# A change to a kernel

A Trainium2 kernel in raw Bass. Each change is traced through the code before it is run; then its result is given, and at the end why.

## The inputs

From the reference program:

~~~python
D_MODEL = 1024
BATCH = 1
SEQ = 2048
DEPTH = 1
ATTN_HEADS = 16
ATTN_KV_HEADS = 4
ATTN_HEAD_DIM = 64
ATTN_WIDTH = ATTN_HEADS * ATTN_HEAD_DIM
KV_WIDTH = ATTN_KV_HEADS * ATTN_HEAD_DIM
WINDOW = 128
ATTN_BLOCK = 128
ROPE_THETA = 10000.0
REC_HEADS = 8
REC_KEY_DIM = 128
REC_VAL_DIM = 128
REC_KEY_WIDTH = REC_HEADS * REC_KEY_DIM
REC_WIDTH = REC_HEADS * REC_VAL_DIM
REC_CHUNK = 64
EPS = 1e-6
D_MIX = ATTN_WIDTH + REC_WIDTH
IN_SPLITS = (ATTN_WIDTH, KV_WIDTH, KV_WIDTH, ATTN_WIDTH,
             REC_KEY_WIDTH, REC_KEY_WIDTH, REC_WIDTH, REC_WIDTH)
IN_WIDTH = sum(IN_SPLITS)
kernel_name = "hymba_swa_sink_hgrn2_adaln"
_drawn_inputs = setup_inputs
def setup_inputs(seed: int = 0) -> dict:
    key = jax.random.key(seed)
    ks = jax.random.split(key, 16)
    f32 = jnp.float32
    x = jax.random.normal(ks[0], (BATCH, SEQ, D_MODEL), f32)
    c = jax.random.normal(ks[1], (BATCH, D_MODEL), f32)
    positions = jnp.broadcast_to(jnp.arange(SEQ, dtype=jnp.int32), (BATCH, SEQ))
    norm_w = 1.0 + 0.02 * jax.random.normal(ks[2], (DEPTH, D_MODEL), f32)
    w_ada = jax.random.normal(ks[3], (DEPTH, D_MODEL, 3 * D_MODEL), f32) * D_MODEL ** -0.5
    b_ada = 0.02 * jax.random.normal(ks[4], (DEPTH, 3 * D_MODEL), f32)
    w_in = jax.random.normal(ks[5], (DEPTH, D_MODEL, IN_WIDTH), f32) * D_MODEL ** -0.5
    q_norm_w = 1.0 + 0.02 * jax.random.normal(ks[6], (DEPTH, ATTN_HEAD_DIM), f32)
    k_norm_w = 1.0 + 0.02 * jax.random.normal(ks[7], (DEPTH, ATTN_HEAD_DIM), f32)
    sinks = 0.5 * jax.random.normal(ks[8], (DEPTH, ATTN_HEADS), f32)
    rec_norm_w = 1.0 + 0.02 * jax.random.normal(ks[9], (DEPTH, REC_VAL_DIM), f32)
    lower_bounds = 0.1 * jax.random.normal(ks[10], (DEPTH + 1, REC_KEY_WIDTH), f32)
    w_out = jax.random.normal(ks[11], (DEPTH, D_MIX, D_MODEL), f32) * D_MIX ** -0.5
    return {"x": x, "c": c, "positions": positions, "norm_w": norm_w,
            "w_ada": w_ada, "b_ada": b_ada, "w_in": w_in, "q_norm_w": q_norm_w,
            "k_norm_w": k_norm_w, "sinks": sinks, "rec_norm_w": rec_norm_w,
            "lower_bounds": lower_bounds, "w_out": w_out}
def setup_inputs(seed=0):
    import zlib
    import numpy as np
    out = dict(_drawn_inputs(seed))
    spreads = {}
    factors = {'norm_w': 3.718, 'q_norm_w': 8.0, 'k_norm_w': 8.0, 'sinks': 200.0, 'rec_norm_w': 21.308}
    for name, (base, spread) in spreads.items():
        noise = np.random.default_rng([zlib.crc32(name.encode()), seed]).standard_normal(out[name].shape)
        drawn = base * np.exp(spread * noise) if base else spread * noise
        out[name] = __import__('jax').numpy.asarray(drawn.astype(out[name].dtype))
    for name, factor in factors.items():
        out[name] = (out[name] * factor).astype(out[name].dtype)
    return out
~~~

## The kernel

This version passes the check below. Parts that the changes do not touch are left out, as marked.

~~~python
from contextlib import ExitStack
import numpy as np
import concourse.bass as bass
from concourse import mybir
F32 = mybir.dt.float32
F32R = mybir.dt.float32r
I32 = mybir.dt.int32
ALU = mybir.AluOpType
ACT = mybir.ActivationFunctionType
AX_X = mybir.AxisListType.X
P = 128
D = 1024
KT = D // P
KH = KT // 2
SEQ = 2048
SEGS = 2
SEG = SEQ // SEGS
NBLK = SEG // P
HEADS, GROUPS, HD = 16, 4, 64
# ... lines 20 to 22 left out
RHEADS, RK = 8, 128
QUAD = 512
QUADS = SEG // QUAD
QB = QUAD // P
CH = 64
NCH = QUAD // CH
# ... lines 29 to 32 left out
HALF = 512
# ... lines 34 to 46 left out
GU = 2
GQ = KH * HALF
PRODS = 7
RING = 8
REC_T = RHEADS * QUADS
# ... lines 52 to 57 left out
AT_S = 2 * KT * SEG * 4
AT_RAW = AT_S + 3 * 2 * GQ * 4
AT_W = AT_RAW + 4 * GQ * 4
# ... lines 61 to 65 left out
def hybrid_layer(nc, x, cT, pos, norm_w, w_ada, b_cols, b_gate, w_in, qk_w, sinks, rec_w, lbT, w_out,
                 ident_d, masks_d, causal_d, freq_d, out, mixed_T, mixed, nat, x_T_d, a21_d, carry_k, carry_v):
    with ExitStack() as ctx:
        def sem(name):
            return ctx.enter_context(nc.semaphore(name))
        bank = [ctx.enter_context(nc.psum_tensor(f"bank{i}", [P, 512], F32)) for i in range(8)]
# ... lines 72 to 92 left out
        def place(at, name, shape, dt=F32):
            with ExitStack() as room:
                if at:
                    room.enter_context(nc.sbuf_tensor(f"{name}_below", [P, at // 4], F32))
                return room.enter_context(nc.sbuf_tensor(name, shape, dt))
        def row(at, *tensors):
            made = []
            for name, shape, dt in tensors:
                made.append(place(at, name, shape, dt))
                at += 4 * int(np.prod(shape[1:]))
            return made, at
        h_lo = place(0, "h_lo", [P, KT, SEG], F32R)
# ... lines 105 to 117 stand in the diff
        for i in range(2):
            at = AT_W + i * 2 * GQ * 4
# ... lines 120 to 127 stand in the diff
        w_hi = [place(AT_S, "w_hi0", [P, REG[0]], F32R), place(AT_S + 2 * 2 * GQ * 4, "w_hi1", [P, REG[1]], F32R)]
        w_lo = [place(AT_S + REG[0] * 4, "w_lo0", [P, REG[0]], F32R),
                place(AT_S + 2 * 2 * GQ * 4 + REG[1] * 4, "w_lo1", [P, REG[1]], F32R)]
        raw = [place(AT_RAW, "raw0", [P, REG[0]]), place(AT_RAW1, "raw1", [P, REG[1]])]
        rot = place(AT_ROT, "rot", [P, NBLK, 2, 2, HD])
        ang, turns, cosv, sinv = row(AT_RAW + REG[0] * 4, *((n, [P, NBLK, HD // 2], F32)
# ... lines 134 to 137 left out
        (wa_sum0, wa_sum1, c_bc, ones, diag_junk, mod_cols, b_col, norm_s, c_in, c_th, lb_in, lb_t), at = row(
            AT_W + 2 * GQ * 4, ("wa_sum0", [P, HALF], F32), ("wa_sum1", [P, HALF], F32), ("c_bc", [P, KT, P], F32),
            ("ones", [P, P], F32), ("diag_junk", [P, 4, P], F32), ("mod_cols", [P, 2 * KT], F32),
            ("b_col", [P, 2 * KT], F32), ("norm_s", [P, KT], F32), ("c_in", [P, KT], F32), ("c_th", [P, KT], F32),
            ("lb_in", [P, 2, RHEADS], F32), ("lb_t", [P, 4, RHEADS], F32))
# ... lines 143 to 158 left out
        made, at = row(AT_W, *sizes)
# ... lines 160 to 170 left out
        (chunk_keep, f_r, k_f, b_cum), at = row(AT_RAW + 2 * GQ * 4, *((n, [P, QUAD], F32) for n in
                                                                      ("chunk_keep", "f_r", "k_f", "b_cum")))
# ... lines 173 to 181 stand in the diff
            *((n, [P, QB, RK], F32) for n in ("a_T", "r_mix0", "r_mix1", "o_sq")))
        assert at <= AT_END - D * 4
        (xt0, xt1, o_ss, o_var, o_rinv), at = row(
            AT_ROT, ("xt0", [P, KH, P], F32), ("xt1", [P, KH, P], F32), ("o_ss", [P, 8], F32), ("o_var", [P, 8], F32),
            ("o_rinv", [P, 8], F32))
        (x_half, g_ones, ga_sum), at = row(at, ("x_half", [P, 8], F32), ("g_ones", [P, P], F32),
# ... lines 188 to 198 left out
        at = 2 * FT * D * 4
        (m_cols1, m_rows1, m_y), at = row(at, ("m_cols1", [P, ATT_F, P], F32), ("m_rows1", [P, RHEADS * RK], F32),
                                          ("m_y", [P, D], F32))
        assert at <= AT_W
        (m_cols0, m_rows0, m_hi0, m_hi1, m_lo0, m_lo1, xo0, xo1), at = row(
            AT_W, ("m_cols0", [P, ATT_F, P], F32), ("m_rows0", [P, RHEADS * RK], F32), ("m_hi0", [P, FT, P], F32R),
            ("m_hi1", [P, FT, P], F32R), ("m_lo0", [P, FT, P], F32R), ("m_lo1", [P, FT, P], F32R), ("xo0", [P, D], F32),
            ("xo1", [P, D], F32))
# ... lines 207 to 222 left out
        t1_ok, t2_ok, t3_ok, t4_ok = sem("t1_ok"), sem("t2_ok"), sem("t3_ok"), sem("t4_ok")
        xq_in = [sem(f"xq_in{q}") for q in range(3)]
        hmod_a, hmod_v = sem("hmod_a"), sem("hmod_v")
        hhi_ok, hop_ok = sem("hhi_ok"), sem("hop_ok")
        sums_ok = sem("sums_ok")
        a21_out, a21_in = sem("a21_out"), sem("a21_in")
        blk_ok = sem("blk_ok")
        p1_ok, comb_ok = sem("p1_ok"), sem("comb_ok")
        c11_ok = sem("c11_ok")
        nat_u2, nat_u3 = sem("nat_u2"), sem("nat_u3")
# ... lines 233 to 257 left out
        ak_ok, at_ok, knat_ok = sem("ak_ok"), sem("at_ok"), sem("knat_ok")
        u_ok, st_ok, o_ok = sem("u_ok"), sem("st_ok"), sem("o_ok")
# ... lines 260 to 279 left out
        def geq(eng, semaphore, v):
            if not isinstance(v, int) or v > 0:
                eng.wait_ge(semaphore, v)
# ... lines 283 to 300 left out
        def region(t, width):
            return t[:, 0:KT * width].rearrange("p (k n) -> p k n", k=KT)
# ... lines 303 to 309 stand in the diff
        X_STAGED = 16 * NBLK // 2
        def comb(n, kind, c):
            return 20 * n + kind[0] + kind[1] * c + 1
# ... lines 313 to 317 left out
        def w_use(s, r_index):
            return s * 8 + r_index
        block = ctx.enter_context(nc.Block())
        @block.sync
        def _(sp):
# ... lines 323 to 330 left out
            def load_quarter(n, q):
                at = ((n % GU) * 4 + q) * GQ
                sp.dma_start(g_raw[q][:].rearrange("p k n -> p (k n)"), w_in[:, at:at + GQ]).then_inc(raw_g[q], 16)
# ... lines 334 to 342 left out
            for dst, src in ((freq[:], freq_d), (pos_i[:], pos), (norm_s[:], norm_w), (b_col[:], b_cols),
                             (qk_wt[:], qk_w), (sink_bc[:], sinks), (rec_col[:], rec_w), (lb_in[:], lbT)):
                sp.dma_start(dst, src).then_inc(const_in, 16)
# ... lines 346 to 352 left out
            for dst, src in ((masks[:], masks_d), (causal[:], causal_d)):
                sp.dma_start(dst, src).then_inc(late_in, 16)
            def nat_out(tile, done, blk, h0):
                sp.dma_start(nat_b[blk, :, :, h0 * RK:(h0 + 2) * RK], tile[:].rearrange("p (a f) -> p a f", a=2)
                             ).then_inc(done, 16)
            def gemm_unit(s, u):
                n = s * GU + u
                b0, h0 = s * NBLK, 4 * u
                last = u == GU - 1
                if u == 0:
                    sp.wait_ge(hmod_a, s + 1)
                    sp.dma_start(a21_d[s], h_f[:, K1, T2]).then_inc(a21_out, 16)
# ... lines 365 to 368 left out
                if not last:
                    sp.wait_ge(wlo_ok, PRODS * n + 4)
                    load_quarter(n + 1, B11)
                    sp.wait_ge(wlo_ok, PRODS * n + 5)
                    load_quarter(n + 1, B12)
                else:
                    sp.wait_ge(wlo_ok, PRODS * n + 5)
                    load_att(0)
# ... lines 377 to 389 stand in the diff
                if not last:
                    sp.wait_ge(wlo_ok, PRODS * n + 7)
                    load_quarter(n + 1, B21)
                for c in range(4):
                    sp.wait_ge(comb_ok, comb(n, COMB_21, c))
                    nat_out(u3[c], nat_u3, b0 + 4 + c, h0)
            def gemm(s):
                for u in range(GU):
                    gemm_unit(s, u)
                done = (s + 1) * GU
                sp.wait_ge(nat_u2, 64 * done)
                sp.wait_ge(nat_u3, 128 * done)
                for c in range(3):
                    sp.wait_ge(nat_c[c], 16 * done * (2 if c == 0 else 1))
            def attention(s):
# ... lines 405 to 430 left out
                for r, fn in ((0, load_att), (1, load_att_b)):
                    sp.wait_ge(lo_ok[r], w_use(s, 0) * 2 + 2)
# ... lines 433 to 438 left out
                with sp.Fori(1, GROUPS - 1) as g:
                    for r, fn in ((0, load_att), (1, load_att_b)):
                        sp.wait_ge(lo_ok[r], g * 2 + (w_use(s, 0) * 2 + 2))
# ... lines 442 to 590 left out
        def _(pe):
# ... lines 592 to 611 left out
            def split_products(dst, pairs, first, last, **more):
                mm = None
                for m, (a, b) in enumerate(pairs):
                    mm = pe.matmul(dst, a, b, start=(first and m == 0), stop=(last and m == 2), **more)
                return mm
            def in_h(k0, t0):
                return lambda c, k: (h_hi[:, k0 + k, t0 + c * P:t0 + (c + 1) * P], h_lo[:, k0 + k, t0 + c * P:t0 + (c + 1) * P])
# ... lines 619 to 625 stand in the diff
                fresh = e not in (1, 5)
                if c == 0:
                    pe.wait_ge(wlo_ok, N + 1)
                    pe.wait_ge(hop_ok, (PRODS + 1) * s + e + 1)
                for k in range(KH):
                    ah, al = operand(c, k)
                    wh, wl = g_hi[N % 2][:, k, :], g_lo[N % 2][:, k, :]
                    mm = split_products(ring(n, at + c)[:, :], ((ah, wh), (ah, wl), (al, wh)), fresh and k == 0,
                                        k == KH - 1, skip_group_check=not fresh)
                mm.then_inc(blk_ok, 1)
# ... lines 636 to 642 stand in the diff
                    pe.wait_ge(x_ev_v, NBLK)
                elif s > 0:
                    done, count = ((fth_ok, 1), (qdec_ok, 1), (at_ok, QB), (knat_ok, 1))[c]
                    pe.wait_ge(done, count * s * REC_T)
                strassen(n, s, 0, c)
            def gemm_unit(s, u):
# ... lines 649 to 652 left out
                for c in range(4):
                    pe.wait_ge(p1_ok, 4 * n + c + 1)
                    strassen(n, s, 1, c)
                for c in range(4):
                    if u > 0:
                        pe.wait_ge(comb_ok, comb(n - 1, COMB_21, c))
# ... lines 659 to 664 left out
                for c in range(4):
                    pe.wait_ge(comb_ok, comb(n, COMB_U2, c))
                    strassen(n, s, 4, c)
                for c in range(4):
# ... lines 669 to 675 stand in the diff
                ah, al = h_hi[:, k, i * P:(i + 1) * P], h_lo[:, k, i * P:(i + 1) * P]
                return split_products(dst, ((ah, wh), (ah, wl), (al, wh)), k == 0, k == KT - 1)
            def project_cols(dst, r, c0, j, k):
                wh, wl = region(w_hi[r], 2 * RK)[:, k, c0:c0 + RK], region(w_lo[r], 2 * RK)[:, k, c0:c0 + RK]
                ah, al = h_hi[:, k, j * QUAD:(j + 1) * QUAD], h_lo[:, k, j * QUAD:(j + 1) * QUAD]
# ... lines 681 to 692 left out
            def project_f(s, h, j):
                r, use = unit_of(h)
                project(r, w_use(s, use), j == 0, lambda k: project_cols(bank[0][:, :], r, 0, j, k)).then_inc(rf_ok, 1)
            def project_q(s, h, j):
                r, use = unit_of(h)
                project(r, w_use(s, use), False, lambda k: project_cols(bank[1][:, :], r, RK, j, k)).then_inc(rq_ok, 1)
            def att_iter(s, g, i, first):
# ... lines 700 to 704 left out
                if head:
                    if first and i == NBLK // 2:
                        pe.wait_ge(hop_ok, (PRODS + 1) * (s + 1))
# ... lines 708 to 745 left out
                if one:
# ... lines 747 to 752 left out
                    for pair in range(0, GH, 2):
                        for m, (tq, tk) in enumerate(((qT_hi, kT_hi), (qT_hi, kT_lo), (qT_lo, kT_hi))):
                            for h in (pair, pair + 1):
                                lo = HD * (h % 2)
# ... lines 757 to 783 left out
            def outputs(T, t):
# ... lines 785 to 790 left out
                pe.wait_ge(st_ok, NCH * (T + 1))
# ... lines 792 to 797 left out
                mm.then_inc(o_ok, 1)
            def chunk_products(T, t):
# ... lines 800 to 809 left out
                mm.then_inc(ak_ok, 1)
            def chunk_states(s, T, t):
# ... lines 812 to 815 left out
                for c in range(NCH):
                    lo, q = CH * (c % 2), c // 2
# ... lines 818 to 820 left out
            def recurrence(s):
                for t in range(REC_T + 2):
# ... lines 823 to 839 left out
                    if t == REC_T and s + 1 < SEGS:
                        gemm_p1(s + 1, 0, 1)
                    if 1 <= t <= REC_T:
# ... lines 843 to 853 stand in the diff
                pe.wait_ge(comb_ok, 20 * GU * (s + 1))
                arrive(pe)
# ... lines 856 to 910 left out
        def _(act):
# ... lines 912 to 917 left out
            def copy_first(m):
                act.wait_ge(x_T, m + 1)
                act.activation(h_f[:, K1, tokens(m)], bank[2 + 2 * (m % 3)][:, :].rearrange("p (k t) -> p k t", k=KH),
                               ACT.Copy).then_inc(x_ev_a, 1)
# ... lines 922 to 928 left out
            act.activation(lb_t[:, 2:4, :], lb_t[:, 0:2, :], ACT.Exp).then_inc(pre_e, 1)
            def weights_hi(n, e):
# ... lines 931 to 948 stand in the diff
            def hi_a11(s):
                act.wait_ge(hmod_v, 3 * s + 1)
                hi(h_hi[:, K1, T1], a11_f[:])
            def hi_a12(s):
                act.wait_ge(hmod_v, 3 * s + 2)
                hi(h_hi[:, K2, T1], a12_f[:])
            def modulate_a21(s):
                if s > 0:
                    act.wait_ge(xq_in[2], 32)
                for k in range(KH):
# ... lines 959 to 979 stand in the diff
                    meet(act, next_phase(s - 1))
                for c in range(4):
# ... lines 982 to 989 stand in the diff
                    hi(s_hi[S4][:], s_f[S4][:])
                weights_hi(n, 5)
                if u == 0:
                    hi(h_hi[:, K2, T2], h_f[:, K2, T2])
                weights_hi(n, 6)
# ... lines 995 to 1005 stand in the diff
                size = size or REG[r]
                for half in (slice(0, size // 2), slice(size // 2, size)):
                    act.activation(w_hi[r][:, half], raw[r][:, half], ACT.Copy).then_inc(hi_ok[r], 1)
# ... lines 1009 to 1014 left out
            def att_iter(s, g, i, first):
# ... lines 1016 to 1028 left out
                if head:
# ... lines 1030 to 1036 left out
                    act.activation(vv[:, i + 1, :], bank[0][:, QW + HD:QKV], ACT.Copy).then_inc(v_read, 1)
                if one:
# ... lines 1039 to 1042 left out
                    act.activation(qT_hi[j % 2][:].rearrange("p a t -> p (a t)"), bank[4][:, 0:2 * P],
                                   ACT.Copy).then_inc(thi_ok, 1)
                    act.activation(kT_hi[:, j + 1, :], bank[4][:, 2 * P:3 * P], ACT.Copy).then_inc(thi_ok, 1)
# ... lines 1046 to 1060 left out
                if two:
# ... lines 1062 to 1065 left out
                    act.activation(pT[j % 2][:, 0:2, :, :].rearrange("p h a q -> p (h a q)"), bank[5][:, :],
                                   ACT.Copy).then_inc(pta_ok, 1)
# ... lines 1068 to 1079 left out
            def recurrence(s):
                for t in range(REC_T + 2):
# ... lines 1082 to 1094 left out
                    if t < REC_T:
                        act.wait_ge(rf_ok, T + 1)
                        geq(act, kout_ok, T)
                        geq(act, kinv_ok, T)
                        act.activation(k_f[:], bank[0][:, :], ACT.Tanh, scale=0.5).then_inc(fth_ok, 1)
                        act.wait_ge(fr_ok, T + 1)
                        act.activation(f_r[:], f_r[:], ACT.Ln, bias=head_par[:, h, 0:1]).then_inc(logf_ok, 1)
# ... lines 1102 to 1107 stand in the diff
                        act.wait_ge(rgs_ok, T if t <= REC_T else T - 1)
                        for q in range(QB):
# ... lines 1110 to 1119 left out
                    if s + 1 < SEGS:
                        if t in X_SQUARES:
                            geq(act, rgs_ok, T)
# ... lines 1123 to 1138 stand in the diff
                    gemm_unit(s, u)
                rotary_angles(s)
# ... lines 1141 to 1153 left out
            def m_rounded(n, b, first):
# ... lines 1155 to 1157 left out
                act.activation(m_hi[b][:, 0:ATT_F, :], m_cols[b][:], ACT.Copy).then_inc(mhi_ok, 1)
                for q in range(2):
                    act.wait_ge(mt_ok, n * 2 + (2 * b + q + 1))
                    at = ATT_F + 4 * q
                    act.activation(m_hi[b][:, at:at + 4, :].rearrange("p f t -> p (f t)"), bank[q][:, :],
                                   ACT.Copy).then_inc(mhi_ok, 1)
            for f in range(FT):
# ... lines 1165 to 1169 left out
                if f < ATT_F:
                    act.activation(wo_hi[:, f, :], wo_raw[:, f, :], ACT.Copy).then_inc(wohi_ok, 1)
# ... lines 1172 to 1178 left out
        def _(dve):
# ... lines 1180 to 1184 left out
            dve.scalar_tensor_tensor(c_act[:], c_th[:], 1.0, c_in[:], ALU.add, ALU.mult).then_inc(c_ready, 1)
# ... lines 1186 to 1206 left out
            dve.tensor_tensor(lb_t[:, 0:2, :], lb_in[:], lb_t[:, 2:3, :].to_broadcast([P, 2, RHEADS]),
                              ALU.subtract).then_inc(pre_v, 1)
            dve.tensor_copy(pos_f[:], pos_i[:]).then_inc(pre_v, 1)
            def mod_sum(t):
# ... lines 1211 to 1215 left out
                for k in range(1, KH):
                    dve.wait_ge(wa_sum_ok, KH * t + k)
                    dve.scalar_tensor_tensor(total, wa[t][:, k, :], c_act[:, k:k + 1], total,
                                             ALU.mult, ALU.add).then_inc(wa_sum_ok, 1)
# ... lines 1220 to 1229 left out
            dve.tensor_tensor(lb_t[:, 0, :], lb_t[:, 2, :], lb_t[:, 3, :], ALU.add).then_inc(pre_v, 1)
# ... lines 1231 to 1235 left out
            dve.tensor_scalar(head_par[:, :, 1], head_par[:, :, 0], -0.5, 0.5, ALU.mult, ALU.add).then_inc(pre_v, 1)
            dve.tensor_scalar(head_par[:, :, 2], head_par[:, :, 0], 0.5, -0.5, ALU.mult, ALU.add).then_inc(pre_v, 1)
# ... lines 1238 to 1247 left out
            dve.tensor_tensor(mod_b[:], mod_cols[:, 0:KT], b_col[:, 0:KT], ALU.add).then_inc(pre_v, 1)
            dve.tensor_tensor(mod_a[:], mod_cols[:, KT:2 * KT], b_col[:, KT:2 * KT], ALU.add).then_inc(pre_v, 1)
            dve.wait_ge(pre_v, 13)
# ... lines 1251 to 1258 stand in the diff
                dve.wait_ge(raw_g[B12], 16 * (n + 1))
# ... lines 1260 to 1266 stand in the diff
                dve.tensor_tensor(g_t2[N % 2][:], g_raw[B22][:], g_raw[B11][:], ALU.subtract).then_inc(t2_ok, 1)
            def weights_t3(n):
                dve.tensor_tensor(g_raw[B12][:], g_raw[B22][:], g_raw[B12][:], ALU.subtract).then_inc(t3_ok, 1)
            def weights_t4(n):
                dve.wait_ge(wlo_ok, PRODS * n + 2)
                dve.tensor_tensor(g_raw[B21][:], g_raw[B21][:], g_raw[B22][:], ALU.subtract).then_inc(t4_ok, 1)
                dve.wait_ge(t4_ok, 2 * n + 1)
                dve.tensor_tensor(g_raw[B21][:], g_raw[B21][:], g_raw[B11][:], ALU.add).then_inc(t4_ok, 1)
            def lo(dst, src, hi, at):
                dve.wait_ge(hhi_ok, at)
                dve.tensor_tensor(dst, src, hi.bitcast(F32), ALU.subtract).then_inc(hop_ok, 1)
# ... lines 1278 to 1291 left out
            def modulate_a22(s):
                if s > 0:
                    dve.wait_ge(xq_in[2], 32)
                modulate(lambda k: h_f[:, KH + k, T2], K2, T2)
            def lo_a11(s):
# ... lines 1297 to 1312 stand in the diff
                    half = slice(m * (size // 2), (m + 1) * (size // 2))
                    dve.wait_ge(hi_ok[r], w * 2 + (m + 1))
                    dve.tensor_tensor(w_lo[r][:, half], raw[r][:, half], w_hi[r][:, half].bitcast(F32),
                                      ALU.subtract).then_inc(lo_ok[r], 1)
            def gemm_unit(s, u):
                n, o0 = s * GU + u, s * (PRODS + 1)
# ... lines 1319 to 1348 stand in the diff
                    meet(dve, next_phase(s - 1))
                weights_lo(n, 5)
                for c in range(4):
# ... lines 1352 to 1376 stand in the diff
                for qk in range(2):
                    w1 = qk_wt[:, qk, 0:H2].unsqueeze(1).to_broadcast([P, NBLK, H2])
# ... lines 1379 to 1383 left out
            def att_iter(s, g, i, first):
# ... lines 1385 to 1389 left out
                if two:
                    j = (i - 2) % NBLK
                    waits = [(s_ok, n + (i - 1))]
                    if past >= 3:
                        waits.append((max_ok, n * 2 + 2 * (i - 2)))
                    if past >= 4:
                        waits.append((pt_ok, n + (i - 3)))
# ... lines 1397 to 1421 left out
                if two:
                    j = (i - 2) % NBLK
                    dve.wait_ge(exp_ok, n * (GH + 1) + (GH + 1) * (i - 1))
                    dve.tensor_tensor(den2, den[j % 2], sink_e[j % 2], ALU.add).then_inc(rden_ok, 1)
# ... lines 1426 to 1469 left out
            def gate_piece(t):
# ... lines 1471 to 1473 left out
                for k in range(KH):
# ... lines 1475 to 1477 left out
                    else:
                        dve.wait_ge(ga_ok, KH * t + k)
                        dve.scalar_tensor_tensor(ga_sum[:], wg[t % 2][:, k, :], c_act[:, kt:kt + 1], ga_sum[:],
                                                 ALU.mult, ALU.add).then_inc(ga_ok, 1)
            def gate_half(t):
# ... lines 1483 to 1485 left out
                dve.tensor_tensor(at, bank[6][:, :], at, ALU.add).then_inc(ga_done, 1)
            def carry_states(s, T, t):
                h, j, b = t // QUADS, t % QUADS, t % 2
                dve.wait_ge(u_ok, T + 1)
                for c in range(NCH):
                    src = state[:, h, :] if j == 0 and c == 0 else s_in[b][:, c, :]
# ... lines 1492 to 1502 left out
                    dve.scalar_tensor_tensor(dst, src, e_b[b][:, c * CH + CH - 1:c * CH + CH],
                                             bank[4 + c % 2][:, (c // 2) * P:(c // 2 + 1) * P],
                                             ALU.mult, ALU.add).then_inc(st_ok, 1)
            def recurrence(s):
# ... lines 1507 to 1510 left out
                if s + 1 == SEGS:
                    dve.memset(g_ones[:], 1.0)
                for t in range(REC_T + 2):
# ... lines 1514 to 1519 stand in the diff
                        dve.scalar_tensor_tensor(rg, o_sq[:].rearrange("p b f -> p (b f)"), 1.0, rg, ALU.add, ALU.mult
# ... lines 1521 to 1529 left out
                    if t < REC_T:
                        dve.wait_ge(fth_ok, T + 1)
                        geq(dve, bcum_ok, T)
                        dve.tensor_scalar(f_r[:], k_f[:], 1.0, head_par[:, h, 1:2], ALU.add, ALU.mult).then_inc(fr_ok, 1)
# ... lines 1534 to 1536 left out
                    if 1 <= t <= REC_T:
                        waits_alone(dve, (ak_ok, T), (o_ok, T - 1))
                        for q in range(QB):
                            dve.copy_predicated(a_T[:, q, :], causal[:], bank[2][:, tokens(q)]).then_inc(at_ok, 1)
                    if t < REC_T:
# ... lines 1542 to 1544 left out
                        dve.tensor_tensor_scan(b_cum[:], chunk_keep[:], f_r[:], 0.0, ALU.mult, ALU.add).then_inc(bcum_ok, 1)
# ... lines 1546 to 1562 left out
                    if t < REC_T:
                        dve.wait_ge(eb_ok, T + 1)
                        dve.wait_ge(rq_ok, T + 1)
                        geq(dve, o_ok, T - 1)
                        dve.tensor_tensor(q_dec[b][:], bank[1][:, :], e_b[b][:], ALU.mult).then_inc(qdec_ok, 1)
                    for half in x_halves(s, t)[1:]:
# ... lines 1569 to 1576 stand in the diff
            dve.wait_ge(x_ev_a, NBLK)
            dve.wait_ge(x_ev_v, NBLK)
            modulate_a11(0)
# ... lines 1580 to 1586 stand in the diff
                    gemm_unit(s, u)
                rotary_tables(s)
# ... lines 1589 to 1608 left out
            def m_rest(n, b):
                dve.wait_ge(mhi_ok, n * 3 + (3 * b + 1))
                dve.tensor_tensor(m_lo[b][:, 0:ATT_F, :], m_cols[b][:], m_hi[b][:, 0:ATT_F, :].bitcast(F32),
                                  ALU.subtract).then_inc(mlo_ok, 1)
                for q in range(2):
                    at = ATT_F + 4 * q
                    dve.wait_ge(mhi_ok, n * 3 + (3 * b + q + 2))
                    dve.tensor_tensor(m_lo[b][:, at:at + 4, :].rearrange("p f t -> p (f t)"), bank[q][:, :],
                                      m_hi[b][:, at:at + 4, :].rearrange("p f t -> p (f t)").bitcast(F32),
                                      ALU.subtract).then_inc(mlo_ok, 1)
            def finish_rows(n, b, first):
# ... lines 1620 to 1627 left out
                for c in range(2):
                    dve.wait_ge(ygate_ok, n * 2 + (2 * b + c + 1))
                    dve.tensor_tensor(xo[b][:, c * HALF:(c + 1) * HALF], xo[b][:, c * HALF:(c + 1) * HALF], y_tmp[c],
                                      ALU.add).then_inc(yout_ok, 1)
# ... lines 1632 to 1770 left out
    return np.eye(P, dtype=np.float32), masks, causal, sign
# ... lines 1772 to 1821 left out
~~~

## The check

Each version is built for the chip and then run in the instruction-level simulator with its race detector on. The run must end, and the outputs must be finite and agree with the reference within bounds. A version can fail by a data race, a semaphore race, a deadlock, NaN or inf, wrong values, a read of memory that it has not written, or a refusal by the build. The simulator fills memory that was never written with NaN and refuses most reads of bytes that still belong to an earlier tile. The race detector takes semaphore waits and drains, with what follows from them, as order. Queue order serves between TensorE's matmuls and transposes, except in the row-tile case below; on another engine it does not order a compute instruction's write after an earlier compute instruction's read, whatever the distance. It also counts as data races, when nothing orders them, two engines on one PSUM bank and 32-partition quadrant, reads included; two matmuls from different row tiles of one tiling mode into one bank and quadrant; and two Pool instructions in which different Q7 cores both read or both write the same 16 partitions, the cores being counted from each operand's start partition. A wait on an engine's compute instruction covers its earlier compute instructions. Most reads of SBUF or PSUM bytes last written under another tensor's name are refused, padding included.

## Change 1, to the kernel above

~~~diff
--- before.py
+++ after.py
@@ -105,13 +105,13 @@
         h_hi = place(KT * SEG * 4, "h_hi", [P, KT, SEG], F32R)
         h_f = place(0, "h_f", [P, KT, SEG])
         x_first = [place(KT * SEG * 4 + m * D * 4, f"x_first{m}", [P, KT, P]) for m in range(NBLK)]
-        S2, S1, S4 = range(3)
+        S4, S1, S2 = range(3)
         s_hi, s_lo, s_f = [], [], []
         for i in range(3):
             at = AT_S + i * 2 * GQ * 4
             s_hi.append(place(at, f"s_hi{i}", [P, KH, QUAD], F32R))
             s_lo.append(place(at + GQ * 4, f"s_lo{i}", [P, KH, QUAD], F32R))
-            s_f.append(place(at + GQ * 4, f"s_f{i}", [P, KH, QUAD]))
+            s_f.append(place(AT_S + 2 * 2 * GQ * 4 if i == S1 else at + GQ * 4, f"s_f{i}", [P, KH, QUAD]))
         B11, B12, B21, B22 = range(4)
         g_raw = [place(AT_RAW + q * GQ * 4, f"g_raw{q}", [P, KH, HALF]) for q in range(4)]
         g_hi, g_lo, g_t2 = [], [], []
@@ -120,8 +120,8 @@
             g_hi.append(place(at, f"g_hi{i}", [P, KH, HALF], F32R))
             g_lo.append(place(at + GQ * 4, f"g_lo{i}", [P, KH, HALF], F32R))
             g_t2.append(place(at + GQ * 4, f"g_t2_{i}", [P, KH, HALF]))
-        a11_f = place(AT_S + GQ * 4, "a11_f", [P, KH, QUAD])
-        a12_f = place(AT_S, "a12_f", [P, KH, QUAD])
+        a11_f = place(AT_S, "a11_f", [P, KH, QUAD])
+        a12_f = place(AT_S + GQ * 4, "a12_f", [P, KH, QUAD])
         u2 = [place(AT_U + c * HALF * 4, f"u2_{c}", [P, HALF]) for c in range(4)]
         u3 = [place(AT_U + (4 + c) * HALF * 4, f"u3_{c}", [P, HALF]) for c in range(4)]
         c22 = [place(AT_C + c * HALF * 4, f"c22_{c}", [P, HALF]) for c in range(3)]
@@ -173,9 +173,9 @@
         assert at <= AT_RAW1
         (r_v0, r_v1, rg_w0, rg_w1), at = row(AT_RAW + GQ * 4, *((n, [P, QB, RK], F32) for n in
                                                                ("r_v0", "r_v1", "rg_w0", "rg_w1")))
-        (s_in0, s_in1, e_b0, e_b1, q_dec0, q_dec1), at = row(
-            AT_W + 2 * GQ * 4, ("s_in0", [P, NCH, RK], F32), ("s_in1", [P, NCH, RK], F32), ("e_b0", [P, QUAD], F32),
-            ("e_b1", [P, QUAD], F32), ("q_dec0", [P, QUAD], F32), ("q_dec1", [P, QUAD], F32))
+        (s_in0, e_b0, q_dec0, s_in1, e_b1, q_dec1), at = row(
+            AT_W + 2 * GQ * 4, ("s_in0", [P, NCH, RK], F32), ("e_b0", [P, QUAD], F32), ("q_dec0", [P, QUAD], F32),
+            ("s_in1", [P, NCH, RK], F32), ("e_b1", [P, QUAD], F32), ("q_dec1", [P, QUAD], F32))
         assert at <= AT_U
         (k_inv0, k_inv1, k_out0, k_out1, k_nat, a_T, r_mix0, r_mix1, o_sq), at = row(
             AT_U, *((n, [P, QUAD], F32) for n in ("k_inv0", "k_inv1", "k_out0", "k_out1", "k_nat")),
@@ -303,7 +303,7 @@
         T1, T2 = slice(0, QUAD), slice(QUAD, SEG)
         K1, K2 = slice(0, KH), slice(KH, KT)
         def ring(n, at):
-            return bank[(n * 20 + at) % RING]
+            return bank[(n * 4 + at) % RING]
         def unit_of(h):
             return h % 2, 4 + h // 2
         COMB_U2, COMB_U3, COMB_22, COMB_12, COMB_21 = (0, 1), (4, 2), (5, 2), (12, 1), (16, 1)
@@ -377,13 +377,14 @@
                 for c in range(4):
                     sp.wait_ge(comb_ok, comb(n, COMB_22, c))
                     nat_out(c22[c % 3], nat_c[c % 3], b0 + 4 + c, h0 + 2)
+                if last:
+                    sp.wait_ge(blk_ok, 4 * (PRODS * n + 5))
+                    sp.dma_start(h_f[:, K1, T2], a21_d[s]).then_inc(a21_in, 16)
                 sp.wait_ge(wlo_ok, PRODS * n + 6)
                 if not last:
                     load_quarter(n + 1, B22)
                 else:
                     load_att_b(0)
-                    sp.wait_ge(blk_ok, 4 * (PRODS * n + 5))
-                    sp.dma_start(h_f[:, K1, T2], a21_d[s]).then_inc(a21_in, 16)
                 for c in range(4):
                     sp.wait_ge(comb_ok, comb(n, COMB_12, c))
                     nat_out(u2[c], nat_u2, b0 + c, h0 + 2)
@@ -619,7 +620,7 @@
             def in_s(i):
                 return lambda c, k: (s_hi[i][:, k, tokens(c)], s_lo[i][:, k, tokens(c)])
             A11, A12, A21, A22 = in_h(0, 0), in_h(KH, 0), in_h(0, QUAD), in_h(KH, QUAD)
-            PRODUCTS = ((0, A11), (0, A12), (4, in_s(S2)), (8, in_s(S1)), (12, A21), (8, in_s(S4)), (16, A22))
+            PRODUCTS = ((0, A11), (0, A12), (4, in_s(S1)), (0, in_s(S2)), (0, A21), (4, in_s(S4)), (0, A22))
             def strassen(n, s, e, c):
                 N = PRODS * n + e
                 at, operand = PRODUCTS[e]
@@ -636,7 +637,7 @@
             def gemm_p1(s, u, c):
                 n = s * GU + u
                 if u > 0:
-                    pe.wait_ge(comb_ok, comb(n - 1, COMB_U3, c))
+                    pe.wait_ge(comb_ok, comb(n - 1, COMB_12, c))
                 elif s == 0 and c == 0:
                     pe.wait_ge(mod_used, MOD_H)
                     pe.wait_ge(x_ev_a, NBLK)
@@ -669,7 +670,7 @@
                     pe.wait_ge(comb_ok, comb(n, COMB_22, c))
                     strassen(n, s, 5, c)
                 for c in range(4):
-                    pe.wait_ge(comb_ok, comb(n, COMB_12, c))
+                    pe.wait_ge(comb_ok, comb(n, COMB_U3, c))
                     strassen(n, s, 6, c)
             def project_rows(dst, r, i, c0, c1, width, k):
                 wh, wl = region(w_hi[r], width)[:, k, c0:c1], region(w_lo[r], width)[:, k, c0:c1]
@@ -843,11 +844,8 @@
                         chunk_states(s, T - 1, t - 1)
                     for half in x_halves(s, t)[1:]:
                         transpose_half(half)
-                    if s + 1 < SEGS and t == REC_T - 1:
-                        gemm_p1(s + 1, 0, 0)
-                    if s + 1 < SEGS and t == REC_T:
-                        gemm_p1(s + 1, 0, 2)
-                        gemm_p1(s + 1, 0, 3)
+                    if s + 1 < SEGS and t >= REC_T - 1:
+                        gemm_p1(s + 1, 0, (0, 2, 3)[t - (REC_T - 1)])
             for s in range(SEGS):
                 for u in range(GU):
                     gemm_unit(s, u)
@@ -931,18 +929,18 @@
                 N = PRODS * n + e
                 if N >= 2:
                     act.wait_ge(blk_ok, 4 * (N - 1))
-                q = (B11, B21, None, B11, B12, B22, B21)[e]
+                q = (B11, B21, B11, None, B12, B22, B21)[e]
                 if e in (0, 1, 5):
                     act.wait_ge(raw_g[q], 16 * (n + 1))
                 if e == 2:
+                    act.wait_ge(t1_ok, n + 1)
+                if e == 3:
                     act.wait_ge(t2_ok, n + 1)
-                if e == 3:
-                    act.wait_ge(t1_ok, n + 1)
                 if e == 4:
                     act.wait_ge(t3_ok, n + 1)
                 if e == 6:
                     act.wait_ge(t4_ok, 2 * n + 2)
-                src = g_t2[N % 2] if e == 2 else g_raw[q]
+                src = g_t2[N % 2] if e == 3 else g_raw[q]
                 act.activation(g_hi[N % 2][:], src[:], ACT.Copy).then_inc(whi_ok, 1)
             def hi(dst, src):
                 act.activation(dst, src, ACT.Copy).then_inc(hhi_ok, 1)
@@ -959,21 +957,20 @@
                     a = act.activation(h_f[:, k, T2], h_f[:, k, T2], ACT.Identity, bias=mod_b[:, k:k + 1],
                                        scale=mod_a[:, k:k + 1])
                 a.then_inc(hmod_a, 1)
+            def copy_p1(s, n, c):
+                act.wait_ge(blk_ok, 4 * PRODS * n + c + 1)
+                geq(act, nat_u2, 64 * n)
+                geq(act, ak_ok, s * REC_T)
+                act.activation(u2[c][:], ring(n, c)[:, :], ACT.Copy).then_inc(p1_ok, 1)
             def gemm_unit(s, u):
                 n = s * GU + u
-                for c in range(4):
-                    act.wait_ge(blk_ok, 4 * PRODS * n + c + 1)
-                    geq(act, nat_u2, 64 * n)
-                    if s > 0 and u == 0:
-                        act.wait_ge(ak_ok, s * REC_T)
-                    act.activation(u2[c][:], ring(n, c)[:, :], ACT.Copy).then_inc(p1_ok, 1)
-                    if c == 0:
-                        if s > 0 and u == 0:
-                            act.wait_ge(o_ok, s * REC_T)
-                        weights_hi(n, 1)
+                if s == 0 or u > 0:
+                    for c in range(4):
+                        copy_p1(s, n, c)
+                        if c == 0:
+                            weights_hi(n, 1)
                 if u == 0:
-                    act.wait_ge(sums_ok, 4 * s + 4)
-                    hi(s_hi[S2][:], s_f[S2][:])
+                    act.wait_ge(sums_ok, 4 * s + 1)
                     hi(s_hi[S1][:], s_f[S1][:])
                 weights_hi(n, 2)
                 if s > 0 and u == 0:
@@ -982,8 +979,13 @@
                     act.wait_ge(blk_ok, 4 * (PRODS * n + 1) + c + 1)
                     geq(act, nat_u3, 128 * n)
                     act.activation(u3[c][:], ring(n, c)[:, :], ACT.Copy).then_inc(c11_ok, 1)
+                    if u == 0 and c == 2:
+                        act.wait_ge(sums_ok, 4 * s + 2)
+                        act.wait_ge(hop_ok, (PRODS + 1) * s + 3)
+                        hi(s_hi[S2][:], s_f[S2][:])
                 weights_hi(n, 3)
                 if u == 0:
+                    act.wait_ge(sums_ok, 4 * s + 4)
                     hi(h_hi[:, K1, T2], h_f[:, K1, T2])
                 weights_hi(n, 4)
                 if u == 0:
@@ -995,11 +997,10 @@
                 if u + 1 < GU:
                     weights_hi(n + 1, 0)
                 else:
-                    act.wait_ge(blk_ok, 4 * (PRODS * n + 4))
-                    split_hi(0, w_use(s, 0))
                     act.wait_ge(a21_in, 16 * (s + 1))
                     hi(h_hi[:, K1, T2], h_f[:, K1, T2])
                     act.wait_ge(blk_ok, 4 * (PRODS * n + 6))
+                    split_hi(0, w_use(s, 0))
                     split_hi(1, w_use(s, 0))
             def split_hi(r, w, size=None):
                 act.wait_ge(raw_in[r], w * 16 + 16)
@@ -1102,6 +1103,14 @@
                     if 1 <= t <= REC_T:
                         act.wait_ge(ak_ok, T)
                         act.activation(k_nat[:], bank[3][:, :], ACT.Copy).then_inc(knat_ok, 1)
+                    if s + 1 < SEGS and t == REC_T:
+                        hi_a12(s + 1)
+                        modulate_a21(s + 1)
+                    if s + 1 < SEGS and t == REC_T + 1:
+                        act.wait_ge(o_ok, T - 2)
+                        weights_hi(GU * (s + 1), 1)
+                        for c in range(3):
+                            copy_p1(s + 1, GU * (s + 1), c)
                     if t >= 2:
                         act.wait_ge(o_ok, T - 1)
                         geq(act, orinv_ok, 2 * (T - 2))
@@ -1123,16 +1132,14 @@
                             square_half(X_SQUARES[t], QB * (T - 1))
                         if t == REC_T - 1:
                             hi_a11(s + 1)
-                        if t == REC_T:
-                            hi_a12(s + 1)
                         if t == REC_T + 1:
-                            modulate_a21(s + 1)
+                            copy_p1(s + 1, GU * (s + 1), 3)
             act.wait_ge(pre_v, 14)
             act.wait_ge(x_ev_a, NBLK)
             act.wait_ge(x_T, NBLK)
-            modulate_a21(0)
             weights_hi(0, 0)
             hi_a11(0)
+            modulate_a21(0)
             hi_a12(0)
             for s in range(SEGS):
                 for u in range(GU):
@@ -1251,8 +1258,8 @@
             dve.scalar_tensor_tensor(mod_a[:], mod_a[:], 1.0, norm_s[:], ALU.add, ALU.mult).then_inc(pre_v, 1)
             def weights_lo(n, e):
                 N = PRODS * n + e
-                q = (B11, B21, None, B11, B12, B22, B21)[e]
-                src = g_t2[N % 2] if e == 2 else g_raw[q]
+                q = (B11, B21, B11, None, B12, B22, B21)[e]
+                src = g_t2[N % 2] if e == 3 else g_raw[q]
                 dve.wait_ge(whi_ok, N + 1)
                 dve.tensor_tensor(g_lo[N % 2][:], src[:], g_hi[N % 2][:].bitcast(F32), ALU.subtract).then_inc(wlo_ok, 1)
             def weights_t1(n):
@@ -1260,7 +1267,7 @@
                 dve.wait_ge(wlo_ok, PRODS * n + 1)
                 dve.tensor_tensor(g_raw[B11][:], g_raw[B12][:], g_raw[B11][:], ALU.subtract).then_inc(t1_ok, 1)
             def weights_t2(n):
-                N = PRODS * n + 2
+                N = PRODS * n + 3
                 dve.wait_ge(blk_ok, 4 * (N - 1))
                 dve.wait_ge(t1_ok, n + 1)
                 dve.wait_ge(raw_g[B22], 16 * (n + 1))
@@ -1297,16 +1304,17 @@
                 lo(h_lo[:, K1, T1], a11_f[:], h_hi[:, K1, T1], s * (PRODS + 1) + 1)
             def lo_a12(s):
                 lo(h_lo[:, K2, T1], a12_f[:], h_hi[:, K2, T1], s * (PRODS + 1) + 2)
-            def gemm_sums(s):
+            def gemm_s1(s):
                 dve.wait_ge(hmod_a, s + 1)
                 dve.wait_ge(hmod_v, 3 * s + 3)
                 dve.tensor_tensor(s_f[S1][:], h_f[:, K1, T2], h_f[:, K2, T2], ALU.add).then_inc(sums_ok, 1)
+            def gemm_sums(s):
+                dve.wait_ge(sums_ok, 4 * s + 1)
+                dve.tensor_tensor(s_f[S2][:], s_f[S1][:], a11_f[:], ALU.subtract).then_inc(sums_ok, 1)
+                dve.wait_ge(sums_ok, 4 * s + 2)
+                dve.tensor_tensor(s_f[S4][:], a12_f[:], s_f[S2][:], ALU.subtract).then_inc(sums_ok, 1)
                 dve.wait_ge(a21_out, 16 * (s + 1))
                 dve.tensor_tensor(h_f[:, K1, T2], a11_f[:], h_f[:, K1, T2], ALU.subtract).then_inc(sums_ok, 1)
-                dve.wait_ge(sums_ok, 4 * s + 2)
-                dve.tensor_tensor(s_f[S2][:], s_f[S1][:], a11_f[:], ALU.subtract).then_inc(sums_ok, 1)
-                dve.wait_ge(sums_ok, 4 * s + 3)
-                dve.tensor_tensor(s_f[S4][:], a12_f[:], s_f[S2][:], ALU.subtract).then_inc(sums_ok, 1)
             def split_lo(r, w, size=None):
                 size = size or REG[r]
                 for m in range(2):
@@ -1319,30 +1327,34 @@
                 N0 = PRODS * n
                 def done(e, c):
                     dve.wait_ge(blk_ok, 4 * (N0 + e) + c + 1)
+                def add_u2(c):
+                    done(3, c)
+                    dve.tensor_tensor(u2[c][:], ring(n, c)[:, :], u2[c][:], ALU.add).then_inc(comb_ok, 1)
+                if s == 0 or u > 0:
+                    weights_lo(n, 1)
+                if s == 0 and u == 0:
+                    modulate_a22(0)
                 if u == 0:
-                    if s == 0:
-                        weights_lo(n, 1)
+                    gemm_s1(s)
+                weights_t1(n)
+                if u == 0:
+                    lo(s_lo[S1][:], s_f[S1][:], s_hi[S1][:], o0 + 3)
+                weights_lo(n, 2)
+                if u == 0:
                     gemm_sums(s)
-                    if s > 0:
-                        weights_lo(n, 1)
-                else:
-                    weights_lo(n, 1)
-                weights_t1(n)
                 weights_t2(n)
                 if u == 0:
-                    lo(s_lo[S2][:], s_f[S2][:], s_hi[S2][:], o0 + 3)
-                weights_lo(n, 2)
-                if u == 0:
-                    lo(s_lo[S1][:], s_f[S1][:], s_hi[S1][:], o0 + 4)
+                    lo(s_lo[S2][:], s_f[S2][:], s_hi[S2][:], o0 + 4)
+                weights_lo(n, 3)
                 weights_t3(n)
-                weights_lo(n, 3)
-                for c in range(4):
-                    done(2, c)
-                    dve.tensor_tensor(u2[c][:], ring(n, 4 + c)[:, :], u2[c][:], ALU.add).then_inc(comb_ok, 1)
                 if u == 0:
                     lo(h_lo[:, K1, T2], h_f[:, K1, T2], h_hi[:, K1, T2], o0 + 5)
                 weights_lo(n, 4)
+                add_u2(0)
+                add_u2(1)
                 weights_t4(n)
+                add_u2(2)
+                add_u2(3)
                 if u == 0:
                     lo(s_lo[S4][:], s_f[S4][:], s_hi[S4][:], o0 + 6)
                 if s > 0 and u == 0:
@@ -1352,25 +1364,25 @@
                     done(4, c)
                     dve.wait_ge(comb_ok, comb(n, COMB_U2, c))
                     dve.wait_ge(nat_u3, 128 * n + 64)
-                    dve.tensor_tensor(u3[c][:], ring(n, 12 + c)[:, :], u2[c][:], ALU.add).then_inc(comb_ok, 1)
+                    dve.tensor_tensor(u3[c][:], ring(n, c)[:, :], u2[c][:], ALU.add).then_inc(comb_ok, 1)
                     dve.wait_ge(comb_ok, comb(n, COMB_U3, c))
                     geq(dve, nat_c[c % 3], (32 * n if c == 0 else 32 * n + 16) if c % 3 == 0 else 16 * n)
-                    dve.tensor_tensor(c22[c % 3][:], ring(n, 8 + c)[:, :], u3[c][:], ALU.add).then_inc(comb_ok, 1)
+                    dve.tensor_tensor(c22[c % 3][:], ring(n, 4 + c)[:, :], u3[c][:], ALU.add).then_inc(comb_ok, 1)
                 if u == 0:
                     lo(h_lo[:, K2, T2], h_f[:, K2, T2], h_hi[:, K2, T2], o0 + 7)
                 weights_lo(n, 6)
                 for c in range(4):
                     done(5, c)
-                    dve.tensor_tensor(u2[c][:], ring(n, 8 + c)[:, :], u2[c][:], ALU.add).then_inc(comb_ok, 1)
+                    dve.tensor_tensor(u2[c][:], ring(n, 4 + c)[:, :], u2[c][:], ALU.add).then_inc(comb_ok, 1)
                 if u + 1 < GU:
                     weights_lo(n + 1, 0)
                 else:
+                    lo(h_lo[:, K1, T2], h_f[:, K1, T2], h_hi[:, K1, T2], o0 + 8)
                     split_lo(0, w_use(s, 0))
-                    lo(h_lo[:, K1, T2], h_f[:, K1, T2], h_hi[:, K1, T2], o0 + 8)
                     split_lo(1, w_use(s, 0))
                 for c in range(4):
                     done(6, c)
-                    dve.tensor_tensor(u3[c][:], ring(n, 16 + c)[:, :], u3[c][:], ALU.add).then_inc(comb_ok, 1)
+                    dve.tensor_tensor(u3[c][:], ring(n, c)[:, :], u3[c][:], ALU.add).then_inc(comb_ok, 1)
             def rotary_tables(s):
                 dve.wait_ge(trig_a, s * 3 + 3)
                 H2 = HD // 2
@@ -1514,6 +1526,10 @@
                     T, h, j, b = s * REC_T + t, t // QUADS, t % QUADS, t % 2
                     if t >= 2:
                         carry_states(s, T - 2, t - 2)
+                    if s + 1 < SEGS and t == REC_T + 1:
+                        lo_a12(s + 1)
+                        dve.wait_ge(o_ok, T - 1)
+                        weights_lo(GU * (s + 1), 1)
                     if 1 <= t <= REC_T:
                         rg = rg_w[1 - b][:].rearrange("p b f -> p (b f)")
                         dve.wait_ge(rgth_ok, T)
@@ -1569,8 +1585,6 @@
                         copy_half(half)
                     if s + 1 < SEGS and t == REC_T - 1:
                         lo_a11(s + 1)
-                    if s + 1 < SEGS and t == REC_T:
-                        lo_a12(s + 1)
                     if s + 1 < SEGS and t == REC_T + 1:
                         modulate_a22(s + 1)
             dve.wait_ge(pre_v, 14)
@@ -1580,7 +1594,6 @@
             weights_lo(0, 0)
             lo_a11(0)
             modulate_a12(0)
-            modulate_a22(0)
             lo_a12(0)
             for s in range(SEGS):
                 for u in range(GU):
~~~

### Trace

1. Hunks in order.
- Placement: `S4, S1, S2 = range(3)`. s_f[S1] moves to AT_S+4·GQ·4, the third slot's s_hi address. a11_f and a12_f swap halves of slot 0.
- s_in/e_b/q_dec are reordered above AT_W+2·GQ·4.
- `ring` stride goes from 20 to 4.
- SP: the a21 reload moves ahead of `load_att_b(0)`.
- PE: PRODUCTS order and ring offsets, the gemm_p1 wait, the e=6 wait, the loop form of gemm_p1.
- ACT: weight sources, `copy_p1`, S1/S2 rounding, tail order, recurrence tail, prologue order.
- DVE: weight sources, t2, gemm_s1/gemm_sums, combination offsets, recurrence tail, prologue.

2. Slots in units of GQ·4 bytes from AT_S: u0..u5. Slot 0 (S4): s_hi u0, s_lo/s_f u1. Slot 1 (S1): s_hi u2, s_lo u3, s_f u4. Slot 2 (S2): s_hi u4, s_lo/s_f u5. a11_f is u0, a12_f u1. GQ = 4·512 = 2048 elements, 8 KiB per unit; AT_RAW = AT_S + 6 units, so u5 fits.

3. Does s_f[S1] at u4 survive long enough? Writer: gemm_s1. Readers: ACT `hi(s_hi[S1])`, DVE lo (hhi 3), DVE gemm_sums S2 = S1 − a11. Then ACT writes s_hi[S2] into u4 after `act.wait_ge(sums_ok, 4 * s + 2)` (S2 computed) and `hop_ok, (PRODS + 1) * s + 3` (S1's lo finished). Both DVE readers are covered. s_lo[S1] is u3, separate. Closed.

4. s_f[S4] = a12 − S2 is written to u1 over a12_f itself, in place under another name. Reads of a12_f come from hi_a12 and lo_a12. lo_a12 is on DVE, an earlier read. Elementwise input and output are at the same addresses, and the read of s_f[S2] in u5 comes before s_lo[S2] overwrites u5. Order of lo_a12's read before S4's write: lo_a12 increments hop_ok; S4 waits `sums_ok, 4*s+2`. A wait on a DVE instruction covers earlier ones, and lo_a12 precedes S1. Good. ACT's hi_a12 finished before lo_a12's hhi wait. Good.
S2 read by S4 against lo(S2) writing u5 in place: lo waits hhi_ok o0+4, an ACT increment. That ACT hi waited sums_ok 4s+2, which does not cover S4 (4s+3). Is S4's read of s_f[S2] ordered before `lo(s_lo[S2])`? Both are DVE. Between them come the a21 subtraction, and `weights_t2` with blk_ok 4(N−1). Product e=2 does not depend on the sums after S1.

5. So what orders S4's read of u5 before the S2 lo write? DVE order does not serve a write after an earlier read. The waits between: a21_out (SP), blk_ok 4(7n+2), t1_ok, raw_g, hhi_ok o0+4. blk_ok at 4(7n+2) for n=0 is 8: products 0 and 1, no dependence on S4. hhi_ok counts ACT: a11, a12, S1, S2. In ACT's order S2's hi precedes `act.wait_ge(sums_ok, 4 * s + 4)`. None follows S4.
The reader may also be covered by the lo's own write: S2's lo is a DVE instruction reading s_f[S2] and writing u5; S4 reads s_f[S2] earlier. Is there a DVE self-wait in the hidden lines? weights_t2 is split at lines 1260 to 1266 but shown: `blk_ok`, `t1_ok`, `raw_g[B22]`, none of which names sums_ok. t1_ok n+1 is incremented by weights_t1, which precedes gemm_sums; it covers nothing of S4.

6. Compare the old order: S1, a21, S2 and S4 were computed and ACT waited `sums_ok, 4*s+4` before both roundings, so both of their lo's came after S4 through hhi_ok. The change lowered the S2 rounding's wait to 4s+2. Does another wait replace it? After the `hi(s_hi[S2])`, `weights_hi(n, 3)` waits t2_ok; `weights_t2` on DVE follows S4. But lo(S2) waits hhi_ok only, and `weights_lo(n, 3)`, whose whi_ok wait would cover t2, stands after lo(S2).7. Correction to step 6: the fact to test is whether any DVE instruction after S4 is waited on before lo(S2). DVE order in unit u=0 is S1, t1, lo(S1), `weights_lo(n, 2)`, S2, S4, a21 subtraction, t2, lo(S2). Instructions after S4 and before lo(S2) increment sums_ok (4s+4) and t2_ok. Who waits on those?
- ACT waits sums_ok 4s+4 after its c11 loop, beyond the S2 rounding at c == 2.
- ACT waits t2_ok in `weights_hi(n, 3)`, also after it.
- raw_g[B22] is a load counted 16·(n+1), started before the unit's products need it, with no tie to S4.
- a21_out is SP's store after hmod_a.

So nothing returns to DVE. With n=0, s=0: lo(S2) waits hhi_ok 4 (a11, a12, S1, S2 rounded), and the rounding waited sums_ok 2 and hop_ok 3. S4 is sums_ok 3. The write to u5 (`s_lo[S2]`, at + GQ·4 of slot 2) and the read of `s_f[S2]` (same address) are unordered. For s=1 the numbers are 6 against S4's 7, the same shape.

8. Is the in-place lo a conflict only with its own read? Its own read and write are one instruction. The conflict is with S4's tensor_tensor, a separate earlier read. The check says queue order on an engine other than TensorE does not order a write after an earlier read, whatever the distance. The Trainium skill's VectorE page describes a pipeline DRAIN per op, but calls it a start-to-start gap and not a fence, so it closes nothing.

9. Remaining places.
- Weight swap: e=2 now takes T1 in g_raw[B11], e=3 takes T2 in g_t2[N % 2] with N=7n+3. PE pairs S1 with e=2 and S2 with e=3, consistent with Strassen–Winograd (S1·T1, S2·T2). g_t2 shares g_lo's slot, last used at N−2; blk_ok 4(N−1) covers product N−2. Closed.
- Ring: n=0 has e=0,1 in banks 0–3, e=2 in 4–7, e=3 and e=4 in 0–3, e=5 accumulating in 4–7, e=6 in 0–3. Product e=5 has `fresh` false and accumulates onto e=2: U3 adds banks 0–3 (e=4) and C22 adds banks 4–7 (e=2) before e=5, and PE waits COMB_22. e=6 overwrites banks 0–3, and waits COMB_U3. Next unit n=1 starts at bank 4, last read by COMB_12, which gemm_p1 now waits. e=2 of n=1 uses banks 0–3, read by COMB_21 of n=0, and the `u > 0` wait is kept. Closed.
- u2 add: bank 0–3 from e=3 plus u2 (P1), wait done(3, c). The printed code orders e=4 on COMB_U2. Closed.

10. Deadlock test, first unit. DVE: lo1, a22, S1 (hmod_a 1, hmod_v 3), t1. ACT: P1 copies, weights_hi 1, S1 rounding on sums_ok 1, weights_hi 2. DVE lo(S1) gives hop 3; PE e=2 waits that. ACT's c11 copies for c=0..2 need only e=1, then wait sums_ok 2 and hop_ok 3, both reachable. weights_hi 3 needs t2, which needs blk_ok 8, already reachable. DVE's lo(K1,T2) waits hhi 5, which ACT gives after sums_ok 4. No cycle appears.

11. `load_quarter(n + 1, B11)` is released at wlo_ok 7n+4, while weights_t4 reads B11 later. Lines 365 to 368 are left out, so any further wait there is unseen and this is left open. Recurrence tail: copy_p1(s+1, …, 3) comes last and the segment-1 gemm_unit skips it and weights_hi 1; DVE's weights_lo 1 is likewise skipped for s>0, u=0. Counts match, four P1 copies each. The tail's weight addresses meet s_in/e_b/q_dec reuse, which the added o_ok waits address; not all lines are printed.

12. Finding: S4's read of s_f[S2] and the lo(S2) write of the same bytes have no semaphore between them, in unit 0 of the first segment and on every schedule as the detector counts order. The open item in step 11 ranks below it, being unseen. The forecast is a data race on u5, met before any value could be compared.

Verdict before the run: it fails with a data race (chance of passing: 9 in 100).

### Result

The version passed the check. It also gave the right result on a Trainium2 chip.

## Why change 1 passed

A near version failed with a data race:

~~~text
RaceCondition: Single-core race (core 0)
READ(s_f1) without proper synchronization with prior op WRITE(s_lo1) which is DVE instruction #106, but this READ is only synchronized with DVE instructions through #105.
Prior Instruction I-11693 : DVE TensorTensor wait:S[hhi_ok]>=3 out=[dt.float32r@s_lo1_set:[[2048, 128], [1, 2048]]] in=[dt.float32@s_f1_set:[[2048, 128], [1, 2048]], dt.float32@s_hi1_set:[[2048, 128], [1, 2048]]] op=AluOpType.subtract  update:S[hop_ok]++1
[cut]
~~~

From that version to this one:

~~~diff
--- before.py
+++ after.py
@@ -112,5 +112,5 @@
             s_hi.append(place(at, f"s_hi{i}", [P, KH, QUAD], F32R))
             s_lo.append(place(at + GQ * 4, f"s_lo{i}", [P, KH, QUAD], F32R))
-            s_f.append(place(at + GQ * 4, f"s_f{i}", [P, KH, QUAD]))
+            s_f.append(place(AT_S + 2 * 2 * GQ * 4 if i == S1 else at + GQ * 4, f"s_f{i}", [P, KH, QUAD]))
         B11, B12, B21, B22 = range(4)
         g_raw = [place(AT_RAW + q * GQ * 4, f"g_raw{q}", [P, KH, HALF]) for q in range(4)]
@@ -982,4 +982,5 @@
                     if u == 0 and c == 2:
                         act.wait_ge(sums_ok, 4 * s + 2)
+                        act.wait_ge(hop_ok, (PRODS + 1) * s + 3)
                         hi(s_hi[S2][:], s_f[S2][:])
                 weights_hi(n, 3)
~~~

The easiest break is the order S1's rounding, S1's remainder, then S2. `lo(s_lo[S1][:], s_f[S1][:], ...)` now runs before `gemm_sums`, which still reads `s_f[S1]`. With `s_f1` and `s_lo1` on the same bytes, the remainder overwrites S1 before S2 uses it. The near run says this: I-11693 writes `s_lo1`, DVE instruction #106, and the later read of `s_f1` is synchronized only through #105. That read is `s_f[S1][:] - a11_f[:]`, the only printed read of `s_f[S1]` behind that remainder.

Here `AT_S + 2 * 2 * GQ * 4 if i == S1` puts `s_f1` on slot 2's `s_hi` bytes, so the remainder still reads it but no longer writes over it. The next writer there is `hi(s_hi[S2][:], ...)` on ACT. It waits `sums_ok, 4 * s + 2` (S2 has read S1) and `hop_ok, (PRODS + 1) * s + 3` (the remainder has read it). By the check's rule that a wait covers an engine's earlier instructions, the `sums_ok` wait alone already covers the remainder, which precedes S2; the added wait alone was not run.

S4's read of `s_f2` before the remainder writes `s_lo2` has no printed semaphore edge. The detector did not report it. Likely the remainder's own read of the same bytes stands in for S4's as the last DVE read; the message does not show this.

The trace in hindsight. Steps 7, 8 and 12 went wrong by turning "nothing returns to DVE" into a nearly certain report. The missing edge is real in the print: `lo(s_lo[S2][:], ...)` waits only `hhi_ok` at o0+4. But the stated rule on a write after an earlier read and this clean run disagree, and step 8, which raised the writer's own read of the same bytes, dismissed it without asking how the detector treats such a writer. The printed code shows that much: `lo` takes `s_f[S2]` as its source and writes `s_lo[S2]` over it, behind S4, the a21 subtraction and T2 on one queue. The Trainium skill's measured same-engine hazard is a read after a write, which the near message also is.

Step 3 had closed the fault that the near version really has. It credited the `hop_ok` wait with covering the remainder without noting that `sums_ok` at 4s+2 already does.

To carry over. When a remainder written in place is moved ahead of another reader of its source, check that the source has bytes of its own until that reader finishes, and that the next writer of those bytes waits for it. Keep this read after a write apart from a later in-place write behind an earlier read on the same engine.
